# A change to a kernel

A Trainium2 kernel in raw Bass. Each change is traced through the code before it is run; then its result is given, and at the end why.

## The inputs

From the reference program:

~~~python
D_MODEL = 2048
BATCH = 1
SEQ = 256
DEPTH = 1
DEC_BATCH = 8
DEC_SEQ = 1
PAST_LEN = 2048
PAGE_SIZE = 128
D_MIX = D_MODEL
D_HGRN = D_MIX // 2
HGRN_DK = 128
HGRN_DV = 128
HGRN_HEADS = D_HGRN // HGRN_DV
D_FORGET = HGRN_HEADS * HGRN_DK
D_POOL = D_MIX - D_HGRN
POOL_WINDOWS = (2, 4, 8, 16)
N_POOL = len(POOL_WINDOWS)
D_PG = D_POOL // N_POOL
POOL_BUF = max(POOL_WINDOWS) - 1
D_IN = 2 * D_FORGET + 2 * D_HGRN + D_POOL
D_FF = -(-(8 * D_MODEL) // (3 * 256)) * 256
PLE_DIM = 256
CHUNK = 16
EPS = 1e-6
kernel_name = "hymba_hgrn2_multiscale_pool_decoder"
_drawn_inputs = setup_inputs
def setup_inputs(seed: int = 0) -> dict:
    key = jax.random.key(seed)
    ks = jax.random.split(key, 20)
    f32 = jnp.float32
    def nrm(k, shape, scale):
        return jax.random.normal(k, shape, f32) * scale
    def gain(k, shape):
        return 1.0 + 0.02 * jax.random.normal(k, shape, f32)
    return {
        'x_prompt': nrm(ks[0], (BATCH, SEQ, D_MODEL), 1.0),
        'x_sample': nrm(ks[1], (DEC_BATCH, DEC_SEQ, D_MODEL), 1.0),
        'state_hgrn': nrm(ks[2], (DEPTH, DEC_BATCH, HGRN_HEADS, HGRN_DK, HGRN_DV), 0.5),
        'state_pool': nrm(ks[3], (DEPTH, DEC_BATCH, POOL_BUF, D_POOL), 1.0),
        'p_prompt': nrm(ks[4], (DEPTH, BATCH, SEQ, PLE_DIM), 1.0),
        'p_sample': nrm(ks[5], (DEPTH, DEC_BATCH, DEC_SEQ, PLE_DIM), 1.0),
        'g_mix': gain(ks[6], (DEPTH, D_MODEL)),
        'w_in': nrm(ks[7], (DEPTH, D_MODEL, D_IN), D_MODEL ** -0.5),
        'lb_logits': nrm(ks[8], (DEPTH, D_FORGET), 0.5),
        'g_head': gain(ks[9], (DEPTH, HGRN_DV)),
        'w_pool': nrm(ks[10], (DEPTH, N_POOL, D_PG, D_PG), D_PG ** -0.5),
        'pool_scale': gain(ks[11], (DEPTH, D_POOL)),
        'w_out': nrm(ks[12], (DEPTH, D_MIX, D_MODEL), D_MIX ** -0.5),
        'g_ffn': gain(ks[13], (DEPTH, D_MODEL)),
        'w_gate_up': nrm(ks[14], (DEPTH, D_MODEL, 2 * D_FF), D_MODEL ** -0.5),
        'w_down': nrm(ks[15], (DEPTH, D_FF, D_MODEL), D_FF ** -0.5),
        'w_ple': nrm(ks[16], (DEPTH, PLE_DIM, D_MODEL), PLE_DIM ** -0.5),
        'g_ple': gain(ks[17], (DEPTH, D_MODEL)),
        'w_ple_gate': nrm(ks[18], (DEPTH, D_MODEL, D_MODEL), D_MODEL ** -0.5),
        'g_final': gain(ks[19], (D_MODEL,)),
    }
def setup_inputs(seed=0):
    import zlib
    import numpy as np
    out = dict(_drawn_inputs(seed))
    spreads = {}
    factors = {'g_head': 7.106, 'pool_scale': 5.444, 'g_ffn': 4.746, 'g_ple': 7.438, 'g_final': 2.91}
    for name, (base, spread) in spreads.items():
        noise = np.random.default_rng([zlib.crc32(name.encode()), seed]).standard_normal(out[name].shape)
        drawn = base * np.exp(spread * noise) if base else spread * noise
        out[name] = __import__('jax').numpy.asarray(drawn.astype(out[name].dtype))
    for name, factor in factors.items():
        out[name] = (out[name] * factor).astype(out[name].dtype)
    return out
~~~

## The kernel

This version passes the check below. Parts that the changes do not touch are left out, as marked.

~~~python
from contextlib import ExitStack
import numpy as np
import concourse.bass as bass
from concourse import mybir
ALU = mybir.AluOpType
ACT = mybir.ActivationFunctionType
F32 = mybir.dt.float32
F16 = mybir.dt.float16
U8 = mybir.dt.uint8
P = 128
D = 2048
KT = D // P
SEQ = 256
NSAMP = 8
TOK = SEQ + NSAMP
HEADS = 8
# ... lines 17 to 24 left out
EPS = 1e-6
LEVELS = 8
COLS = 512
BLOCK_KT = 2
TPG = COLS // P
RAW_SLOTS = 4
HL_SLOTS = 8
AHEAD = 4
WSCALE = 1024.0
NSCALE = 8.0
HSCALE = 0.25
C_N = 1.0 / (WSCALE * NSCALE)
# ... lines 37 to 39 left out
QSCALE = DK ** -0.5
# ... lines 41 to 46 left out
NVEC = sum(n for _, n in VEC_ROWS)
# ... lines 48 to 91 left out
S_IN = Stage(None, 10, 8)
OUT_GROUPS = D // COLS
S_OUT_O, S_OUT_P = [], []
for _ in range(OUT_GROUPS):
    S_OUT_O.append(Stage(S_OUT_O[-1] if S_OUT_O else S_IN, 1, 4))
S_POOL = Stage(S_OUT_O[-1], 1, 2, closed=True)
for _ in range(OUT_GROUPS):
# ... lines 99 to 107 left out
IN_KIND = ("q", "f", "v", "q", "f", "v", "g", "g", "u", "u")
IN_HALF = (0, 0, 0, 1, 1, 1, 0, 1, 0, 1)
IN_GATED = (0, 1, 3, 4, 6, 7)
IN_BLOCKS = S_IN.b_end
QUAD_AT = (17, 41)
SAMPLE_AT = (26, 38, 50, 58)
BUF_AT, U_LAST_AT, OSS_AT = 44, (73, 81), 70
RMS_AT, ROOT_AT, SAMPLE_ROOT_AT = 64, 65, 71
# ... lines 116 to 122 stand in the diff
MIX_BLOCKS += [(st, 0, j) for st in S_OUT_P for j in range(4)]
# ... lines 124 to 135 stand in the diff
        _r = _b - QUAD_AT[_c]
        if _r == 0:
            JOBS += [(f"dg_{_c}_{a}", "dve") for a in range(2)]
        elif _r in range(2, 16, 2):
            JOBS += [(f"lv_{_c}_{_r // 2 - 1}", "dve")]
        elif _r in (9, 11):
            JOBS += [(f"vt_{2 * _c + (_r - 9) // 2}", "act")]
# ... lines 143 to 160 left out
    if _b in U_LAST_AT:
# ... lines 162 to 164 left out
    if _b in O_MIX_AT:
# ... lines 166 to 168 left out
Y_AT = (4, 5, 6)
# ... lines 170 to 172 left out
Y_LAST, Y_CUT = (KT - 1) * P, (KT - 1) * P // 2
JOB = {name: n for n, (name, _) in enumerate(JOBS)}
JOB_BANKS = 4
MASKS = P + (LEVELS - 1) * (P // 2)
# ... lines 177 to 180 left out
def drain_of(name):
    return JOBS[JOB[name]][1], drained_value(JOB[name])
def build(nc, io):
    with ExitStack() as ctx:
        def sb(name, shape, dt=F32):
            return ctx.enter_context(nc.sbuf_tensor(name, shape, dt))
        def sem(name):
            return ctx.enter_context(nc.semaphore(name))
        raw = sb("raw", [P, RAW_SLOTS, BLOCK_KT * COLS])
        hi = sb("hi", [P, HL_SLOTS, BLOCK_KT * COLS], F16)
        lo = sb("lo", [P, HL_SLOTS, BLOCK_KT * COLS], F16)
        nrm = sb("nrm", [P, KT * TOK])
        mix = sb("mix", [P, KT * TOK])
        xe = sb("xe", [P, 3 * D])
        big = sb("big", [P, 6 * HEADS * TOK])
        hid = sb("hid", [P, KT * TOK])
        n_hi = nrm[:, 0:KT * TOK // 2].bitcast(F16).rearrange("p (k t) -> p k t", t=TOK)
        n_lo = nrm[:, KT * TOK // 2:].bitcast(F16).rearrange("p (k t) -> p k t", t=TOK)
        m_hi = mix[:, 0:KT * TOK // 2].bitcast(F16).rearrange("p (k t) -> p k t", t=TOK)
        m_lo = mix[:, KT * TOK // 2:].bitcast(F16).rearrange("p (k t) -> p k t", t=TOK)
        x_tok = xe[:, 0:2 * D].rearrange("p (a d) -> p a d", a=2)
        x_smp = xe[0:NSAMP, 2 * D:3 * D]
        e_all = xe[:, 0:KT * TOK].rearrange("p (k t) -> p k t", t=TOK)
        h_all = hid[:, :].rearrange("p (k t) -> p k t", t=TOK)
        def part(n):
            return big[:, n * HEADS * TOK:(n + 1) * HEADS * TOK].rearrange("p (h t) -> p h t", t=TOK)
        q_all, f_all, k_all, v_all, sg_all, u_all = (part(n) for n in range(6))
        pd_all = u_all
        FFW = FT * TOK // 2
# ... lines 210 to 216 stand in the diff
        junk = big[:, 4 * D:5 * D]
        masks_f = big[:, 5 * D:5 * D + MASKS]
        e_sq, e_ssq = mix[:, 0:TOK], mix[:, TOK:2 * TOK]
        y_tok = big[:, 0:2 * D].rearrange("p (a d) -> p a d", a=2)
        y_smp = big[0:NSAMP, 2 * D:3 * D]
        pd_hi = big[:, 0:HEADS * TOK // 2].bitcast(F16).rearrange("p (k t) -> p k t", t=TOK)
        pd_lo = big[:, HEADS * TOK // 2:HEADS * TOK].bitcast(F16).rearrange("p (k t) -> p k t", t=TOK)
        scores = mix[:, 0:1536].rearrange("p (a h t) -> p a h t", a=3, h=4)
# ... lines 225 to 240 left out
        gate_t = sb("gate_t", [P, TPG, TOK])
        a32 = sb("a32", [P, 2, TOK])
        tg32 = sb("tg32", [P, 2, TOK])
        ident = sb("ident", [P, P])
        ones = sb("ones", [P, P])
        ident16 = sb("ident16", [P, P], F16)
        masks = sb("masks", [P, MASKS], U8)
        rcnt = sb("rcnt", [P, 4, 16])
        win_sel = sb("win_sel", [NSAMP * POOL_BUF, 4, NSAMP])
        vec = sb("vec", [P, NVEC])
        gm8 = sb("gm8", [P, KT])
        gf8 = sb("gf8", [P, KT])
        gh8 = sb("gh8", [P, 1])
        ps8 = sb("ps8", [P, 8])
        lbt = sb("lbt", [P, 4, 8])
        nomlb = sb("nomlb", [P, 8])
        ss = sb("ss", [P, 3])
        rs = sb("rs", [P, 3])
        rt = sb("rt", [P, HEADS * 2])
        ss_o = sb("ss_o", [P, HEADS, 2])
        rs_o = sb("rs_o", [P, HEADS, 2])
        o_smp = sb("o_smp", [P, HEADS, NSAMP])
        o_sq = sb("o_sq", [P, HEADS, NSAMP])
        o_ms = sb("o_ms", [P, HEADS, NSAMP])
        pt_hi = sb("pt_hi", [P, 2, TOK], F16)
        pt_lo = sb("pt_lo", [P, 2, TOK], F16)
# ... lines 267 to 272 stand in the diff
        hi_done, lo_done, used = sem("hi_done"), sem("lo_done"), sem("used")
        acc_done, acc_free = sem("acc_done"), sem("acc_free")
        gate_ready = sem("gate_ready")
        job_done = sem("job_done")
        drained = {"act": sem("drained_act"), "dve": sem("drained_dve")}
        x_in = [sem("x_in0"), sem("x_in1"), sem("x_in_smp")]
        id_in, c_in, v_in, p_in, buf_in = sem("id_in"), sem("c_in"), sem("v_in"), sem("p_in"), sem("buf_in")
# ... lines 280 to 286 stand in the diff
        lev_ready, tot_ready, zero_ready = sem("lev_ready"), sem("tot_ready"), sem("zero_ready")
        sf_out = sem("sf_out")
        pool_ready, pd_hi_ready, pd_ready = sem("pool_ready"), sem("pd_hi_ready"), sem("pd_ready")
        mix_tmp, mix_hi, mix_ready = sem("mix_tmp"), sem("mix_hi"), sem("mix_ready")
        chain = sem("chain")
        esum_ready, hsq_ready, diag_ready = sem("esum_ready"), sem("hsq_ready"), sem("diag_ready")
        out_chain, ffn_chain, down_chain, gate_chain = (sem(n) for n in ("out_chain", "ffn_chain", "down_chain", "gate_chain"))
        e_rstd, e_ready, osq_ready, kv4_ready, xn_bc, rs_final = sem("e_rstd"), sem("e_ready"), sem("osq_ready"), sem("kv4_ready"), sem("xn_bc"), sem("rs_final")
        y_scaled_dve, y_scaled_act = sem("y_scaled_dve"), sem("y_scaled_act")
        rs0_ready, xn_act = sem("rs0_ready"), sem("xn_act")
        ff_ready, hg_ready, xn_o = sem("ff_ready"), sem("hg_ready"), sem("xn_o")
# ... lines 298 to 300 left out
        def y_bank(eng, name):
            eng.wait_ge(job_done, job_value(name))
# ... lines 303 to 315 left out
        def _(sp):
# ... lines 317 to 376 left out
        def _(pool):
# ... lines 378 to 380 left out
            for name, n in VEC_ROWS:
                at = VEC_AT[name][0]
                src = io[name].rearrange("a (k p) -> (a k) p", p=P) if name != "g_final" else \
# ... lines 384 to 419 left out
        def _(act):
            def split(st, i, j):
                act.wait_ge(landed[st.raw_slot(j)], 16 * st.landed(i, j))
                b = st.block(i, j)
                if not (isinstance(b, int) and b < HL_SLOTS):
                    act.wait_ge(used, b - st.hl_before(i, j) + 1)
                nc.scalar.activation(hi[:, st.hl_slot(j), :], raw[:, st.raw_slot(j), :], ACT.Copy,
                                     scale=WSCALE).then_inc(hi_done, 1)
            def gates(st, i, ns, c, j=0, reuse=False):
                for n in ns:
# ... lines 430 to 432 left out
                    nc.scalar.activation(gate_t[:, n, :], acc[:, n, 0:TOK], ACT.Sigmoid, scale=c).then_inc(gate_ready, 1)
            def group(st, i, evac, nxt=None, between=None):
                for j in range(AHEAD, st.bpg):
                    split(st, i, j)
                    if between and j == AHEAD + 1:
                        between()
                if nxt is None:
                    for j in range(AHEAD):
                        split(st, i + 1, j)
                else:
                    for j in range(min(AHEAD, nxt.bpg)):
                        split(nxt, 0, j)
# ... lines 445 to 472 stand in the diff
                    return
                dst = v_all if IN_KIND[i] == "v" else u_all
                for n in range(TPG):
                    wait_tile(act, S_IN, i, n)
                    nc.scalar.activation(dst[:, TPG * IN_HALF[i] + n, :], acc[:, n, 0:TOK], ACT.Copy, scale=C_N)\
                        .then_inc(acc_free, 1)
            def quad_part(c, r):
                if r in (9, 11):
                    name = f"vt_{2 * c + (r - 9) // 2}"
                    wait_job(name)
                    nc.scalar.activation(v_tok[:, r - 9:r - 7], wrk[:, JOB[name] % JOB_BANKS, :]
                                         .rearrange("p (h a v) -> p h a v", h=2, a=2), ACT.Copy).then_inc(drained["act"], 1)
                elif r == 16:
                    wait_job(f"cr_{c}")
                    nc.scalar.activation(scores[:, 2], wrk[:, JOB[f"cr_{c}"] % JOB_BANKS, :]
                                         .rearrange("p (h t) -> p h t", h=4), ACT.Copy).then_inc(drained["act"], 1)
                elif r in (18, 19):
                    name = f"ks_{2 * c + r - 18}"
                    wait_job(name)
                    nc.scalar.activation(k_end_tok[:, 2 * r - 36:2 * r - 34], wrk[:, JOB[name] % JOB_BANKS, :]
                                         .rearrange("p (h a v) -> p h a v", h=2, a=2), ACT.Copy).then_inc(drained["act"], 1)
                elif r in (20, 21):
# ... lines 495 to 499 left out
                    for h in range(2):
                        for a in range(2):
                            nc.scalar.activation((a32, tg32)[h][:, a, 0:P], o_ps[:, h, a, :], ACT.Square,
                                                 accum_out=ss_o[:, 2 * p + h, a:a + 1])
# ... lines 504 to 541 left out
            def square_h(i):
                for n in range(TPG):
                    act.wait_ge(acc_free, S_OUT_P[i].tile(0, n) + 1)
                    act.wait_ge(out_chain, i * TPG + (n + 1))
                    nc.scalar.activation(gate_t[:, n, :], h_all[:, i * TPG + n, :], ACT.Square).then_inc(hsq_ready, 1)
            for b in range(MIX_END):
                st, i, j = MIX_BLOCKS[b]
                if st is S_IN and j == 7:
                    evict_in(i)
                if st is S_POOL:
# ... lines 552 to 562 stand in the diff
                for c in range(QUADS):
                    quad_part(c, b - QUAD_AT[c])
                for p in range(PAIRS):
                    sample_part(p, b - SAMPLE_AT[p])
                if b in U_LAST_AT:
                    n = U_LAST_AT.index(b)
                    wait_job(f"ut_{n}")
                    nc.scalar.activation(u_last[:, n * 512:(n + 1) * 512],
                                         wrk[0:POOL_BUF + NSAMP, JOB[f"ut_{n}"] % JOB_BANKS, :], ACT.Copy)\
                        .then_inc(drained["act"], 1)
                if b == PD_HI_AT:
                    act.wait_ge(pool_ready, len(WINDOWS))
                    act.wait_ge(pd_ready, 1)
                    nc.scalar.activation(pd_hi, pd_all, ACT.Copy, scale=NSCALE).then_inc(pd_hi_ready, 1)
                if b == ROOT_AT:
                    act.wait_ge(mean_ready, 2)
                    nc.scalar.activation(rs_o[:], rs_o[:], ACT.Sqrt).then_inc(rstd_ready, 1)
                if b == SAMPLE_ROOT_AT:
                    act.wait_ge(mean_ready, 3)
                    nc.scalar.activation(o_sq[:], o_sq[:], ACT.Sqrt).then_inc(rstd_ready, 1)
# ... lines 583 to 587 left out
            for j in range(4):
                split(S_FFN, 0, j)
                for n in range(TPG):
                    wait_tile(act, S_PLE, 0, n, j)
                    nc.scalar.activation(e_all[:, TPG * j + n, :], acc[:, n, 0:TOK], ACT.Copy, scale=C_N)\
                        .then_inc(acc_free, 1)
                if j == 0:
# ... lines 595 to 601 stand in the diff
            group(S_FFN, S_FFN.groups - 1, lambda: gates(S_FFN, S_FFN.groups - 1, range(2), C_FFN), S_DOWN)
            act.wait_ge(mean_ready, 5)
            nc.scalar.activation(rstd_bc, rstd_bc, ACT.Sqrt).then_inc(rstd_ready, 1)
            with act.Fori(0, S_DOWN.groups - 1) as i:
                group(S_DOWN, i, lambda: None)
            group(S_DOWN, S_DOWN.groups - 1, lambda: None, S_GATE)
            act.wait_ge(e_ready, KT)
# ... lines 609 to 612 left out
            def y_taken(c):
                nc.scalar.activation(y_tok[:, 1, y_cols(c)], y_bank(act, f"yp_{c}_1")[:, 0:len(Y_GROUPS[c]) * P], ACT.Copy)\
                    .then_inc(drained["act"], 1)
# ... lines 616 to 629 left out
            for n, cols in enumerate((slice(0, Y_CUT), slice(Y_CUT, Y_LAST))):
# ... lines 631 to 636 left out
                if n == 1:
                    act.wait_ge(drained["act"], drain_of("yl_1")[1])
                    cols = slice(Y_CUT, D)
                act.dma_start(io["y_prompt"][0, P:SEQ, cols], y_tok[:, 1, cols]).then_inc(stored, 16)
        @block.vector
        def _(dve):
            links = [0]
            stt, ts, tt = nc.vector.scalar_tensor_tensor, nc.vector.tensor_scalar, nc.vector.tensor_tensor
            def link(ins):
                if isinstance(ins, str):
                    dve.wait_ge(drained["dve"], drain_of(ins)[1])
                    return
                links[0] += 1
                ins.then_inc(chain, 1)
                dve.wait_ge(chain, links[0])
            def split(st, i, j):
                dve.wait_ge(hi_done, st.block(i, j) + 1)
                stt(lo[:, st.hl_slot(j), :], raw[:, st.raw_slot(j), :], WSCALE, hi[:, st.hl_slot(j), :],
                    ALU.mult, ALU.subtract).then_inc(lo_done, 1)
# ... lines 656 to 664 left out
            def wait_job(name):
                dve.wait_ge(job_done, job_value(name))
            def newton(r, v, tmp):
                link(stt(tmp, r, -0.5, r, ALU.mult, ALU.mult))
                link(tt(tmp, tmp, v, ALU.mult))
                return stt(r, tmp, 1.5, r, ALU.add, ALU.mult)
            def token_rstd(name, n):
                ts(ss[:, 0:2], bank(name)[:, 0:2], 1.0 / D, EPS, ALU.mult, ALU.add)
                link(drain(ts(ss[0:NSAMP, 2:3], bank(name)[0:NSAMP, 2:3], 1.0 / D, EPS, ALU.mult, ALU.add), name))
                nc.vector.reciprocal(rs[:], ss[:]).then_inc(mean_ready, 1)
                dve.wait_ge(rstd_ready, n)
                return newton(rs[:], ss[:], rt[:, 0:3])
            def rstd_row(name, n):
                link(drain(ts(h_sq, bank(name)[:, 0:TOK], 1.0 / D, EPS, ALU.mult, ALU.add), name))
                nc.vector.reciprocal(rstd_bc, h_sq).then_inc(mean_ready, 1)
                dve.wait_ge(rstd_ready, n)
                return newton(rstd_bc, h_sq, tg32[:, 0, :])
            def drain(ins, name):
                ins.then_inc(drained["dve"], 1)
# ... lines 684 to 734 stand in the diff
                return one(x, i, n).rearrange("p a t -> p (a t)")
            def evict_in(i):
                if i not in IN_GATED:
                    return
                gate0, at = IN_GATED.index(i) * TPG, TPG * IN_HALF[i]
                for n in range(TPG):
# ... lines 741 to 746 left out
                    else:
                        dst, scale = (q_all, C_N * QSCALE) if IN_KIND[i] == "q" else (sg_all, C_N)
                        stt(dst[:, k, :], acc[:, n, 0:TOK], scale, gate_t[:, n, :], ALU.mult, ALU.mult).then_inc(acc_free, 1)
# ... lines 750 to 776 left out
            def sample_halves(c):
# ... lines 778 to 783 left out
                src = [x[:, hs, SEQ:TOK].unsqueeze(3).to_broadcast([P, 4, NSAMP, 2]) for x in (k_all, v_all)]
# ... lines 785 to 890 left out
            def out_tiles(st, i):
                for n in range(TPG):
                    wait_tile(dve, st, 0, n)
                    h = h_all[:, i * TPG + n, :]
                    stt(h, acc[:, n, 0:TOK], C_N, h, ALU.mult, ALU.add).then_inc(acc_free, 1)
            def out_sums(i):
                for n in range(TPG):
                    dve.wait_ge(hsq_ready, i * TPG + (n + 1))
                    dve.wait_ge(out_chain, i * TPG + (TPG + n))
                    tt(h_ssq, h_ssq, gate_t[:, n, :], ALU.add).then_inc(out_chain, 1)
            for b in range(MIX_END):
# ... lines 902 to 904 left out
                if st in S_OUT_O and j == 3:
                    if st is S_OUT_O[0]:
                        dve.wait_ge(drained["act"], drain_of(f"xt_{KT - 1}")[1])
                    out_tiles(st, S_OUT_O.index(st))
                if st is S_POOL:
                    pooled(j)
                if st in S_OUT_P and j == 3 and st is not S_OUT_P[-1]:
                    dve.wait_ge(acc_free, st.tile(0, 0))
                    out_tiles(st, S_OUT_P.index(st))
# ... lines 914 to 924 stand in the diff
                    wait_job("sb")
                    drain(nc.vector.tensor_copy(sb_sum[:].rearrange("p k b -> p (k b)"), bank("sb")[:, 0:64]), "sb")
                if b in WINDOW_AT:
                    window(WINDOW_AT.index(b))
                if b == U_LAST_AT[1]:
                    sample_windows()
                if b == RMS_AT:
                    dve.wait_ge(drained["act"], drain_of(f"o_{PAIRS - 1}")[1])
                    link(ts(ss_o[:], ss_o[:], 1.0 / P, EPS, ALU.mult, ALU.add))
                    nc.vector.reciprocal(rs_o[:], ss_o[:]).then_inc(mean_ready, 1)
                if b == ROOT_AT + 1:
                    dve.wait_ge(rstd_ready, 3)
                    link(newton(rs_o[:], ss_o[:], rt[:].rearrange("p (h a) -> p h a", a=2)))
                if b == OSS_AT - 1:
                    dve.wait_ge(drained["dve"], drain_of(f"os_{PAIRS - 1}")[1])
                    tt(o_sq[:], o_smp[:], o_smp[:], ALU.mult).then_inc(osq_ready, 1)
                if b == SAMPLE_ROOT_AT + 1:
                    dve.wait_ge(rstd_ready, 4)
# ... lines 943 to 974 left out
            ts(diag_smp, ident[0:NSAMP, 0:NSAMP], rs[0:NSAMP, 2:3], None, ALU.mult).then_inc(diag_ready, 1)
            split(S_FFN, 0, 1)
            wait_job("hb")
            for k in range(KT + 2):
                if k < KT:
                    if k in (4, 8):
                        split(S_FFN, 0, 1 + k // 4)
                    if k >= 4:
                        dve.wait_ge(n_ready, k - 3)
# ... lines 984 to 990 stand in the diff
                    tt(n_lo[:, k - 2, :], ntmp(k - 2), n_hi[:, k - 2, :], ALU.subtract).then_inc(n_ready, 1)
            def evac_ffn(i):
                for n in range(2):
                    dve.wait_ge(gate_ready, i * 2 + (SIG_FFN + n + 1))
                    stt(tg32[:, n, :], acc[:, n, 0:TOK], C_FFN, gate_t[:, n, :], ALU.mult, ALU.mult).then_inc(acc_free, 1)
                dve.wait_ge(acc_free, S_FFN.tile(i, 2))
                for n in range(2):
                    wait_tile(dve, S_FFN, i, 2 + n)
                    stt(a32[:, n, :], acc[:, 2 + n, 0:TOK], C_FFN, tg32[:, n, :], ALU.mult, ALU.mult).then_inc(acc_free, 1)
                dve.wait_ge(acc_free, S_FFN.tile(i, 4))
                fh = ff_hi[:, bass.ds(i * 2, 2), :]
                ts(fh, a32[:], 1.0, None, ALU.mult).then_inc(ffn_chain, 1)
                dve.wait_ge(ffn_chain, i + 1)
                tt(ff_lo[:, bass.ds(i * 2, 2), :], a32[:], fh, ALU.subtract).then_inc(ff_ready, 1)
            def square_e(i):
                e = tile_of(e_all, i, 0) if isinstance(i, int) else e_all[:, bass.ds(i, 1)].rearrange("p a t -> p (a t)")
                tt(e_sq, e, e, ALU.mult).then_inc(esum_ready, 1)
                dve.wait_ge(esum_ready, i * 2 + 1)
                tt(e_ssq, e_ssq, e_sq, ALU.add).then_inc(esum_ready, 1)
# ... lines 1010 to 1103 left out
        def _(pe):
            mm = nc.tensor.matmul
            def stream(st, i, x_hi, x_lo, ready=None, layout=None, sigmoid_frees=False, woven=None):
                for j in range(st.bpg):
                    pe.wait_ge(lo_done, st.block(i, j) + 1)
                    if ready:
                        ready(j)
                    small = woven(j) if woven else iter(())
                    narrow = st.one_tile(i)
                    for n in (j // 2,) if narrow else range(TPG):
                        if j == 0 or st.closed or (narrow and j % 2 == 0):
                            t = st.tile(i, n, j)
                            if sigmoid_frees:
                                pe.wait_ge(gate_ready, t - (S_GATE.t0 - SIG_GATE) - (TPG - 1))
                            elif not (isinstance(t, int) and t < TPG):
                                pe.wait_ge(acc_free, t - (TPG - 1))
                        out = acc[:, n, 0:TOK]
                        for kk in range(8 if narrow else BLOCK_KT):
                            at, kt = layout(j, n, kk) if layout else (kk * COLS + n * P, BLOCK_KT * j + kk)
                            if narrow:
                                at, kt = kk * P, 8 * (j % 2) + kk
                            wh = hi[:, st.hl_slot(j), at:at + P]
                            wl = lo[:, st.hl_slot(j), at:at + P]
                            first = kk == 0 and (j == 0 or st.closed)
                            final = kk == BLOCK_KT - 1 and (j == st.bpg - 1 or st.closed)
                            if narrow:
                                first, final = kk == 0 and j % 2 == 0, kk == 7 and j % 2 == 1
                            mm(out, wh, x_hi[:, kt, :], start=first, stop=False)
                            next(small, None)
                            mm(out, wh, x_lo[:, kt, :], start=False, stop=False)
                            next(small, None)
                            last = mm(out, wl, x_hi[:, kt, :], start=False, stop=final)
                            if narrow:
                                if kk == 7:
                                    last.then_inc(used, 1)
                            elif kk == BLOCK_KT - 1:
                                if n == TPG - 1:
                                    last.then_inc(used, 1)
                                elif final:
                                    last.then_inc(acc_done, 1)
                            next(small, None)
                    for _ in small:
                        pass
            def job(name):
                n = JOB[name]
# ... lines 1149 to 1176 stand in the diff
                for n in range(8):
                    at = 16 * (p % 2) + 4 * (n % 4)
                    last = nc.tensor.transpose(out[:, n * P:(n + 1) * P],
                                               kv_wide[p // 2][:, n // 4, at:at + 4, :].rearrange("p c r -> p (c r)"),
                                               ident16[:])
                    if n == 7:
                        last.then_inc(job_done, 1)
                    yield
            def prompt_v(p):
                out = job(f"vt_{p}")
                for n in range(4):
                    last = nc.tensor.transpose(out[:, n * P:(n + 1) * P],
                                               v_all[:, 2 * p + n // 2, (n % 2) * P:(n % 2 + 1) * P], ident[:])
                    if n == 3:
                        last.then_inc(job_done, 1)
                    yield
            def outer(p, bs):
                if bs[0] == 0:
                    pe.wait_ge(drained["act"], drain_of(f"kv_{p}")[1])
# ... lines 1196 to 1312 left out
            def last_u(n):
                pe.wait_ge(acc_free, (9 + n) * TPG)
                out = job(f"ut_{n}")
                for k in range(4):
                    last = nc.tensor.transpose(out[0:POOL_BUF + NSAMP, k * P:(k + 1) * P],
                                               u_all[:, 4 * n + k, SEQ - POOL_BUF:TOK], ident[:])
                    if k == 3:
                        last.then_inc(job_done, 1)
                    yield
            def sample_sums():
                out = job("oss")
                pe.wait_ge(osq_ready, 1)
                mm(out[:, 0:64], ones[:], o_sq[:].rearrange("p h b -> p (h b)"), start=True, stop=True).then_inc(job_done, 1)
                yield
            def o_features(j):
                out = job(f"ot_{j}")
                pe.wait_ge(xn_o, 4 * (j + 1))
                for n in range(4):
                    last = nc.tensor.transpose(out[:, n * P:(n + 1) * P], o_tok[:, 2 * j + n // 2, n % 2, :], ident[:])
# ... lines 1332 to 1343 stand in the diff
                yield
# ... lines 1345 to 1353 stand in the diff
                for c in range(QUADS):
                    yield from quad_jobs(c, b - QUAD_AT[c])
                for p in range(PAIRS):
                    yield from sample_jobs(p, b - SAMPLE_AT[p])
                if b == BUF_AT:
                    yield from buffer_sums()
# ... lines 1360 to 1367 left out
            def out_ready(j):
                if j == 0:
                    pe.wait_ge(drained["dve"], drain_of("ot_1")[1])
                    pe.wait_ge(mix_ready, 2)
                if j == 2:
                    pe.wait_ge(drained["dve"], drain_of(f"ot_{PAIRS - 1}")[1])
            for i, st in enumerate(S_OUT_O):
                stream(st, 0, m_hi, m_lo, ready=out_ready if i == 0 else None,
                       woven=lambda j: in_jobs(IN_BLOCKS + 4 * i + j))
# ... lines 1377 to 1423 left out
            stream(S_GATE, S_GATE.groups - 1, n_hi, n_lo, sigmoid_frees=True,
                   woven=lambda j: y_transposes(Y_AT.index(j)) if j in Y_AT else iter(()))
# ... lines 1426 to 1446 left out
def _constants():
    s, t = np.arange(P)[:, None], np.arange(P)[None, :]
    masks = [s == t]
# ... lines 1450 to 1452 left out
    masks = np.concatenate(masks, 1).astype(np.float32)
# ... lines 1454 to 1462 left out
def kernel(**inputs):
# ... lines 1464 to 1466 left out
    arrays, io = {}, {}
    given = {n: np.ascontiguousarray(inputs[n]) for n in _INS} | _constants()
    for name, a in given.items():
        arrays[f"in_{name}_dram"] = a
        io[name] = nc.dram_tensor(f"in_{name}_dram", a.shape, mybir.dt.from_np(a.dtype), kind="ExternalInput").ap()
    for name, shape in _OUTS:
        io[name] = nc.dram_tensor(f"out_{name}_dram", shape, F32, kind="ExternalOutput").ap()
# ... lines 1474 to 1476 left out
~~~

## The check

Each version is built for the chip and then run in the instruction-level simulator with its race detector on. The run must end, and the outputs must be finite and agree with the reference within bounds. A version can fail by a data race, a semaphore race, a deadlock, NaN or inf, wrong values, a read of memory that it has not written, or a refusal by the build. The simulator fills memory that was never written with NaN and refuses most reads of bytes that still belong to an earlier tile.

## Change 1, to the kernel above

~~~diff
--- before.py
+++ after.py
@@ -116,7 +116,11 @@
 O_NORM_AT, O_MIX_AT, SAMPLE_MIX_AT = (66, 67, 69, 71), (68, 70, 72, 74), 74
 WINDOW_AT = (75, 77, 82, 84)
 PD_HI_AT, PD_LO_AT = 86, 88
-X_AT = 8
+X_AT, PT_AT, EXP_AT, CONST_AT = 8, 16, 2, 4
+IDLE_MMS = (24, 16, 8, 16)
+HALF_D = D // 2
+EARLY_SPLITS = (2, 4, 8, 12, 14)
+X_SCALED = 5
 MIX_BLOCKS = [(S_IN, b // 8, b % 8) for b in range(IN_BLOCKS)]
 MIX_BLOCKS += [(st, 0, j) for st in S_OUT_O for j in range(4)]
 MIX_BLOCKS += [(S_POOL, 0, j) for j in range(2)]
@@ -124,12 +128,11 @@
 MIX_END = len(MIX_BLOCKS)
 POOL_AT = IN_BLOCKS + 4 * OUT_GROUPS
 MIX_BLOCKS += [(S_PLE, 0, j) for j in range(4)]
-JOBS = [("vec", "dve")]
+JOBS = [("xs", "dve"), ("xq", "dve"), ("vec", "dve")]
 JOBS += [(f"n1_{k}", "dve") for k in range(KT)]
-JOBS += [(f"pt_{k}", "dve") for k in range(2)]
 for _b in range(MIX_END):
-    if _b == X_AT:
-        JOBS += [("xs", "act")]
+    if _b == PT_AT:
+        JOBS += [(f"pt_{k}", "dve") for k in range(2)]
     if _b in range(X_AT, X_AT + KT // 2):
         JOBS += [(f"xt_{2 * (_b - X_AT) + _n}", "act") for _n in range(2)]
     for _c in range(QUADS):
@@ -210,7 +213,6 @@
         ff_hi = big[:, 0:FFW].bitcast(F16).rearrange("p (k t) -> p k t", t=TOK)
         ff_lo = big[:, FFW:2 * FFW].bitcast(F16).rearrange("p (k t) -> p k t", t=TOK)
         xn_tok = big[:, 0:2 * D].rearrange("p (a d) -> p a d", a=2)
-        xn_smp = big[0:NSAMP, 2 * D:3 * D]
         ple_tok = big[:, 3 * D:3 * D + 2 * PLE].rearrange("p (a d) -> p a d", a=2)
         ple_smp = big[0:NSAMP, 3 * D + 2 * PLE:3 * D + 3 * PLE]
         vec_rows = big[0:NVEC, 3 * D + 3 * PLE:3 * D + 3 * PLE + P]
@@ -267,6 +269,12 @@
         h_sq, h_ssq = a32[:, 0, :], a32[:, 1, :]
         rstd_bc = gate_t[:, TPG - 1, :]
         diag, diag_smp = tg32[:, 0, 0:SEQ], tg32[0:NSAMP, 1, 0:NSAMP]
+        ss10, rs10, nt10 = (gate_t[:, n, 0:2 + NSAMP] for n in range(3))
+        sq_act, sq_dve = gate_t[:, 3, 0:2], gate_t[:, 3, 8:10]
+        xs_sq = mix[:, 0:KT * NSAMP].rearrange("p (k b) -> p k b", b=NSAMP)
+        xs_n = mix[:, KT * NSAMP:2 * KT * NSAMP].rearrange("p (k b) -> p k b", b=NSAMP)
+        xs_ssq = mix[:, 2 * KT * NSAMP:2 * KT * NSAMP + NSAMP]
+        idle16 = hi[:, HL_SLOTS - 1, 0:TOK]
         acc = ctx.enter_context(nc.psum_tensor("acc", [P, TPG, 512], F32))
         wrk = ctx.enter_context(nc.psum_tensor("wrk", [P, JOB_BANKS, 512], F32))
         landed = [sem(f"landed{s}") for s in range(RAW_SLOTS)]
@@ -280,7 +288,7 @@
         state_in = [sem("state_in0"), sem("state_in1")]
         state_out = [sem("state_out0"), sem("state_out1")]
         stored, buf_stored = sem("stored"), sem("buf_stored")
-        const_ready = sem("const_ready")
+        const_ready, idle_ready, xq_ready, ns_ready = sem("const_ready"), sem("idle_ready"), sem("xq_ready"), sem("ns_ready")
         sq_ready, mean_ready, rstd_ready, xn_ready = sem("sq_ready"), sem("mean_ready"), sem("rstd_ready"), sem("xn_ready")
         n_hi_ready, n_ready = sem("n_hi_ready"), sem("n_ready")
         q16_ready, s_hi_ready, s_lo_ready = sem("q16_ready"), sem("s_hi_ready"), sem("s_lo_ready")
@@ -445,28 +453,33 @@
                 evac()
             def wait_job(name):
                 act.wait_ge(job_done, job_value(name))
+            act.dma_start(ident[:], io["c_ident"]).then_inc(id_in, 16)
             act.dma_start(x_smp, io["x_sample"][:, 0, :]).then_inc(x_in[2], 16)
-            act.dma_start(ident[:], io["c_ident"]).then_inc(id_in, 16)
             act.wait_ge(const_ready, 1)
-            for n, a in enumerate((2, 0, 1)):
+            nc.scalar.activation(rs[:], ss[:], ACT.Sqrt)
+            for a in range(2):
                 act.wait_ge(x_in[a], 16)
-                if n:
-                    act.wait_ge(sq_ready, n)
-                m, src = (NSAMP, x_smp) if a == 2 else (P, x_tok[:, a, :])
-                nc.scalar.activation(junk[0:m, :], src, ACT.Square, accum_out=ss[0:m, a:a + 1]).then_inc(sq_ready, 1)
+                if a:
+                    act.wait_ge(sq_ready, a)
+                nc.scalar.activation(junk[:, 0:HALF_D], x_tok[:, a, 0:HALF_D], ACT.Square, accum_out=sq_act[:, a:a + 1])\
+                    .then_inc(sq_ready, 1)
             act.wait_ge(mean_ready, 1)
-            nc.scalar.activation(rs[:], rs[:], ACT.Sqrt).then_inc(rstd_ready, 1)
+            nc.scalar.activation(rs10, rs10, ACT.Sqrt).then_inc(rstd_ready, 1)
+            split(S_IN, 0, 0)
             act.wait_ge(rs0_ready, 1)
-            nc.scalar.activation(xn_tok[:, 1, :], x_tok[:, 1, :], ACT.Copy, scale=rs[:, 1:2]).then_inc(xn_act, 1)
-            split(S_IN, 0, 0)
+            def x_scaled(c):
+                cols = slice(c * COLS, (c + 1) * COLS)
+                nc.scalar.activation(xn_tok[:, 1, cols], x_tok[:, 1, cols], ACT.Copy, scale=rs10[:, 1:2]).then_inc(xn_act, 1)
+            x_scaled(1)
             act.wait_ge(const_ready, 2)
             for k in range(KT):
-                if k % 4 == 2 and k > 4:
-                    split(S_IN, 0, k // 4)
+                if k in EARLY_SPLITS:
+                    split(S_IN, 0, EARLY_SPLITS.index(k) + 1)
+                if k in (2, 4):
+                    x_scaled(k // 2 + 1)
                 wait_job(f"n1_{k}")
-                nc.scalar.activation(n_hi[:, k, :], wrk[:, JOB[f"n1_{k}"] % JOB_BANKS, 0:TOK], ACT.Copy,
+                nc.scalar.activation(n_hi[:, k, 0:SEQ], wrk[:, JOB[f"n1_{k}"] % JOB_BANKS, 0:SEQ], ACT.Copy,
                                      scale=gm8[:, k:k + 1]).then_inc(n_hi_ready, 1)
-            nc.scalar.activation(lbt[:, 1, :], lbt[:, 0, :], ACT.Exp).then_inc(rstd_ready, 1)
             def evict_in(i):
                 if i in IN_GATED:
                     gates(S_IN, i, range(TPG), C_N)
@@ -552,11 +565,11 @@
                     pooled(j)
                 if st in S_OUT_P and j == 3 and st is not S_OUT_P[-1]:
                     square_h(S_OUT_P.index(st))
-                split(*MIX_BLOCKS[b + AHEAD])
-                if b == X_AT:
-                    wait_job("xs")
-                    nc.scalar.activation(h_all[:, :, SEQ:TOK], wrk[:, JOB["xs"] % JOB_BANKS, 0:KT * NSAMP]
-                                         .rearrange("p (k b) -> p k b", b=NSAMP), ACT.Copy).then_inc(drained["act"], 1)
+                if b + AHEAD > len(EARLY_SPLITS):
+                    split(*MIX_BLOCKS[b + AHEAD])
+                if b == EXP_AT:
+                    act.wait_ge(const_ready, 3)
+                    nc.scalar.activation(lbt[:, 1, :], lbt[:, 0, :], ACT.Exp).then_inc(rstd_ready, 1)
                 if b in range(X_AT, X_AT + KT // 2):
                     for n in range(2):
                         x_tile(2 * (b - X_AT) + n)
@@ -595,7 +608,7 @@
                     act.wait_ge(mean_ready, 4)
                     nc.scalar.activation(rs[:], rs[:], ACT.Sqrt).then_inc(rstd_ready, 1)
                 for k in ((), range(0, 2), range(2, 6), range(6, KT))[j]:
-                    act.wait_ge(xn_ready, 2 + k + 1)
+                    act.wait_ge(xn_ready, X_SCALED + k + 1)
                     nc.scalar.activation(n_hi[:, k, :], ntmp(k), ACT.Copy).then_inc(n_hi_ready, 1)
             with act.Fori(0, S_FFN.groups - 1) as i:
                 group(S_FFN, i, lambda: gates(S_FFN, i, range(2), C_FFN))
@@ -684,51 +697,80 @@
                 return name
             def bank(name):
                 return wrk[:, JOB[name] % JOB_BANKS, :]
+            nc.vector.memset(idle16, 0.0).then_inc(idle_ready, 1)
             nc.vector.memset(ones[:], 1.0)
-            nc.vector.memset(ss[:], 1.0).then_inc(const_ready, 1)
-            dve.wait_ge(sq_ready, 3)
-            link(ts(ss[:], ss[:], 1.0 / D, EPS, ALU.mult, ALU.add))
-            nc.vector.reciprocal(rs[:], ss[:]).then_inc(mean_ready, 1)
-            dve.wait_ge(rstd_ready, 1)
-            newton(rs[:], ss[:], rt[:, 0:3]).then_inc(rs0_ready, 1)
-            dve.wait_ge(rs0_ready, 1)
-            dve.wait_ge(x_in[2], 16)
-            dve.wait_ge(x_in[0], 16)
-            ts(xn_smp, x_smp, rs[0:NSAMP, 2:3], None, ALU.mult).then_inc(xn_ready, 1)
-            ts(xn_tok[:, 0, :], x_tok[:, 0, :], rs[:, 0:1], None, ALU.mult).then_inc(xn_ready, 1)
+            nc.vector.memset(ss[:], 1.0)
+            nc.vector.memset(ss10, 1.0).then_inc(const_ready, 1)
+            dve.wait_ge(const_ready, 1)
+            def half_squares(a):
+                dve.wait_ge(x_in[a], 16)
+                x = x_tok[:, a, HALF_D:]
+                link(nc.vector.tensor_tensor_reduce(junk[:, HALF_D:], x, x, 1.0, 0.0, ALU.mult, ALU.add, sq_dve[:, a:a + 1]))
+            wait_job("xs")
+            x_s = h_all[:, :, SEQ:TOK]
+            link(drain(nc.vector.tensor_copy(x_s, bank("xs")[:, 0:KT * NSAMP].rearrange("p (k b) -> p k b", b=NSAMP)), "xs"))
+            link(tt(xs_sq, x_s, x_s, ALU.mult))
+            nc.vector.reduce_sum(xs_ssq, xs_sq.rearrange("p k b -> p b k"), axis=mybir.AxisListType.X).then_inc(xq_ready, 1)
+            half_squares(0)
+            wait_job("xq")
+            drain(ts(ss10[:, 2:], bank("xq")[:, 0:NSAMP], 1.0 / D, EPS, ALU.mult, ALU.add), "xq")
+            half_squares(1)
+            dve.wait_ge(sq_ready, 2)
+            link(tt(ss10[:, 0:2], sq_act, sq_dve, ALU.add))
+            link(ts(ss10[:, 0:2], ss10[:, 0:2], 1.0 / D, EPS, ALU.mult, ALU.add))
+            dve.wait_ge(drained["dve"], drain_of("xq")[1])
+            nc.vector.reciprocal(rs10, ss10).then_inc(mean_ready, 1)
             wait_job("vec")
             drain(nc.vector.tensor_copy(vec[:], bank("vec")[:, 0:NVEC]), "vec")
-            dve.wait_ge(drained["dve"], 1)
+            dve.wait_ge(drained["dve"], drain_of("vec")[1])
             def v(name):
                 at, n = VEC_AT[name]
                 return vec[:, at:at + n]
-            ts(gf8[:], v("g_ffn"), NSCALE, None, ALU.mult)
-            ts(gh8[:], v("g_head"), NSCALE, None, ALU.mult)
-            ts(ps8[:], v("pool_scale"), NSCALE * C_N, None, ALU.mult)
-            link(ts(gm8[:], v("g_mix"), NSCALE, None, ALU.mult))
-            tt(lbt[:, 0, :], v("lb_logits"), v("lb_logits"), ALU.subtract).then_inc(const_ready, 1)
+            ts(gm8[:], v("g_mix"), NSCALE, None, ALU.mult).then_inc(const_ready, 1)
             dve.wait_ge(const_ready, 2)
+            link(tt(xs_n, x_s, gm8[:].unsqueeze(2).to_broadcast([P, KT, NSAMP]), ALU.mult))
+            dve.wait_ge(rstd_ready, 1)
+            newton(rs10, ss10, nt10).then_inc(rs0_ready, 1)
+            dve.wait_ge(rs0_ready, 1)
+            def x_scaled(a, c):
+                cols = slice(c * COLS, (c + 1) * COLS)
+                ts(xn_tok[:, a, cols], x_tok[:, a, cols], rs10[:, a:a + 1], None, ALU.mult).then_inc(xn_ready, 1)
+            for a in range(2):
+                x_scaled(a, 0)
+            link(tt(xs_n, xs_n, rs10[:, 2:].unsqueeze(1).to_broadcast([P, KT, NSAMP]), ALU.mult))
+            link(nc.vector.tensor_copy(n_hi[:, :, SEQ:TOK], xs_n))
+            tt(n_lo[:, :, SEQ:TOK], xs_n, n_hi[:, :, SEQ:TOK], ALU.subtract).then_inc(ns_ready, 1)
+            x_scaled(0, 1)
             split(S_IN, 0, 0)
             for k in range(KT):
-                if k % 4 == 2 and k > 4:
-                    split(S_IN, 0, k // 4)
+                if k in EARLY_SPLITS:
+                    split(S_IN, 0, EARLY_SPLITS.index(k) + 1)
+                if k in (2, 4):
+                    x_scaled(0, k // 2 + 1)
                 dve.wait_ge(n_hi_ready, k + 1)
-                drain(stt(n_lo[:, k, :], bank(f"n1_{k}")[:, 0:TOK], gm8[:, k:k + 1], n_hi[:, k, :],
+                drain(stt(n_lo[:, k, 0:SEQ], bank(f"n1_{k}")[:, 0:SEQ], gm8[:, k:k + 1], n_hi[:, k, 0:SEQ],
                           ALU.mult, ALU.subtract), f"n1_{k}")
-            dve.wait_ge(rstd_ready, 2)
-            dve.wait_ge(c_in, 48)
-            nc.vector.tensor_copy(ident16[:], ident[:])
-            link(nc.vector.tensor_copy(masks[:], masks_f))
-            link(nc.vector.reciprocal(lbt[:, 2, :], lbt[:, 1, :]))
-            link(tt(lbt[:, 2, :], lbt[:, 1, :], lbt[:, 2, :], ALU.mult))
-            link(tt(lbt[:, 0, :], lbt[:, 2, :], lbt[:, 2, :], ALU.subtract))
-            link(ts(lbt[:, 3, :], lbt[:, 0, :], -1.0, 1.0, ALU.mult, ALU.add))
-            ts(nomlb[:], lbt[:, 3, :], -1.0, None, ALU.mult)
-            for k in range(2):
-                wait_job(f"pt_{k}")
-                link(ts(pt_hi[:, k, :], bank(f"pt_{k}")[:, 0:TOK], NSCALE, None, ALU.mult))
-                drain(stt(pt_lo[:, k, :], bank(f"pt_{k}")[:, 0:TOK], NSCALE, pt_hi[:, k, :],
-                          ALU.mult, ALU.subtract), f"pt_{k}")
+            def vectors():
+                ts(gf8[:], v("g_ffn"), NSCALE, None, ALU.mult)
+                ts(gh8[:], v("g_head"), NSCALE, None, ALU.mult)
+                ts(ps8[:], v("pool_scale"), NSCALE * C_N, None, ALU.mult)
+                tt(lbt[:, 0, :], v("lb_logits"), v("lb_logits"), ALU.subtract).then_inc(const_ready, 1)
+            def constants():
+                dve.wait_ge(rstd_ready, 2)
+                dve.wait_ge(c_in, 48)
+                nc.vector.tensor_copy(ident16[:], ident[:])
+                link(nc.vector.tensor_copy(masks[:], masks_f))
+                link(nc.vector.reciprocal(lbt[:, 2, :], lbt[:, 1, :]))
+                link(tt(lbt[:, 2, :], lbt[:, 1, :], lbt[:, 2, :], ALU.mult))
+                link(tt(lbt[:, 0, :], lbt[:, 2, :], lbt[:, 2, :], ALU.subtract))
+                link(ts(lbt[:, 3, :], lbt[:, 0, :], -1.0, 1.0, ALU.mult, ALU.add))
+                link(ts(nomlb[:], lbt[:, 3, :], -1.0, None, ALU.mult))
+            def ple_tokens():
+                for k in range(2):
+                    wait_job(f"pt_{k}")
+                    link(ts(pt_hi[:, k, :], bank(f"pt_{k}")[:, 0:TOK], NSCALE, None, ALU.mult))
+                    drain(stt(pt_lo[:, k, :], bank(f"pt_{k}")[:, 0:TOK], NSCALE, pt_hi[:, k, :],
+                              ALU.mult, ALU.subtract), f"pt_{k}")
             def one(x, i, n=0):
                 return x[:, bass.ds(i * TPG + n, 1)]
             def tile_of(x, i, n):
@@ -914,11 +956,18 @@
                     out_sums(S_OUT_P.index(st))
                 for c in range(QUADS):
                     quad_update(c, b - QUAD_AT[c])
-                split(*MIX_BLOCKS[b + AHEAD])
+                if b + AHEAD > len(EARLY_SPLITS):
+                    split(*MIX_BLOCKS[b + AHEAD])
                 for c in range(QUADS):
                     quad_rest(c, b - QUAD_AT[c])
                 for p in range(PAIRS):
                     sample_rest(p, b - SAMPLE_AT[p])
+                if b == 0:
+                    vectors()
+                if b == CONST_AT:
+                    constants()
+                if b == PT_AT:
+                    ple_tokens()
                 if b in (24, 48):
                     sample_halves(b // 24 - 1)
                 if b == BUF_AT:
@@ -984,7 +1033,7 @@
                     n_part = stt(ntmp(k), h_all[:, k, :], gf8[:, k:k + 1], bank("hb")[:, 0:TOK], ALU.mult, ALU.mult)
                     n_part.then_inc(xn_ready, 1)
                     if k == KT - 1:
-                        dve.wait_ge(xn_ready, 2 + KT)
+                        dve.wait_ge(xn_ready, X_SCALED + KT)
                         drain(nc.vector.memset(e_ssq, 0.0), "hb")
                 if k >= 2:
                     dve.wait_ge(n_hi_ready, KT + k - 1)
@@ -1149,28 +1198,58 @@
                 if n >= JOB_BANKS:
                     pe.wait_ge(drained[JOBS[n - JOB_BANKS][1]], drained_value(n - JOB_BANKS))
                 return wrk[:, n % JOB_BANKS, :]
-            def tokens_to_features(out, src, smp, k):
-                for a in range(2):
-                    nc.tensor.transpose(out[:, a * P:(a + 1) * P], src[:, a, k * P:(k + 1) * P], ident[:])
-                return nc.tensor.transpose(out[:, SEQ:TOK], smp[:, k * P:(k + 1) * P], ident[0:NSAMP, 0:NSAMP])
+            def idle_matmuls(n):
+                for _ in range(n):
+                    mm(wrk[:, JOB_BANKS - 1, 0:TOK], idle16[:, 0:P], idle16, start=True, stop=True)
+            pe.wait_ge(idle_ready, 1)
+            idle_matmuls(IDLE_MMS[0])
             pe.wait_ge(id_in, 16)
+            pe.wait_ge(x_in[2], 16)
+            out = job("xs")
+            for k in range(KT):
+                last = nc.tensor.transpose(out[:, k * NSAMP:(k + 1) * NSAMP], x_smp[:, k * P:(k + 1) * P],
+                                           ident[0:NSAMP, 0:NSAMP])
+            last.then_inc(job_done, 1)
+            idle_matmuls(IDLE_MMS[1])
+            pe.wait_ge(const_ready, 1)
+            pe.wait_ge(xq_ready, 1)
+            mm(job("xq")[:, 0:NSAMP], ones[:], xs_ssq, start=True, stop=True).then_inc(job_done, 1)
+            idle_matmuls(IDLE_MMS[2])
             pe.wait_ge(v_in, 16 * len(VEC_ROWS))
             nc.tensor.transpose(job("vec")[:, 0:NVEC], vec_rows, ident[0:NVEC, 0:NVEC]).then_inc(job_done, 1)
-            pe.wait_ge(xn_ready, 2)
-            pe.wait_ge(xn_act, 1)
-            def n_transposes(c):
-                for k in range(4 * c, 4 * c + 4):
-                    tokens_to_features(job(f"n1_{k}"), xn_tok, xn_smp, k).then_inc(job_done, 1)
-            n_transposes(0)
+            idle_matmuls(IDLE_MMS[3])
+            def n_features(k):
+                out = job(f"n1_{k}")
+                if k % 4 == 0:
+                    pe.wait_ge(xn_ready, 2 + k // 4)
+                    pe.wait_ge(xn_act, k // 4)
+                nc.tensor.transpose(out[:, 0:P], xn_tok[:, 0, k * P:(k + 1) * P], ident[:])
+                yield
+                nc.tensor.transpose(out[:, P:SEQ], xn_tok[:, 1, k * P:(k + 1) * P], ident[:]).then_inc(job_done, 1)
+                yield
+            for k in range(4):
+                for _ in n_features(k):
+                    pass
+            def first_ready(j):
+                if j == 0:
+                    pe.wait_ge(ns_ready, 1)
+                pe.wait_ge(drained["dve"], drain_of(f"n1_{2 * j + 1}")[1])
             def first_jobs(j):
-                if j < 3:
-                    n_transposes(j + 1)
-                if j == 3:
-                    pe.wait_ge(p_in, 32)
-                    for k in range(2):
-                        tokens_to_features(job(f"pt_{k}"), ple_tok, ple_smp, k).then_inc(job_done, 1)
-                pe.wait_ge(drained["dve"], drain_of(f"n1_{2 * j + 1}")[1])
-            stream(S_IN, 0, n_hi, n_lo, ready=first_jobs)
+                for k in (2 * j + 4, 2 * j + 5):
+                    if k < KT:
+                        yield from n_features(k)
+            stream(S_IN, 0, n_hi, n_lo, ready=first_ready, woven=first_jobs)
+            def ple_features():
+                pe.wait_ge(p_in, 32)
+                outs = [job(f"pt_{k}") for k in range(2)]
+                for k, out in enumerate(outs):
+                    for a in range(2):
+                        nc.tensor.transpose(out[:, a * P:(a + 1) * P], ple_tok[:, a, k * P:(k + 1) * P], ident[:])
+                        yield
+                for k, out in enumerate(outs):
+                    nc.tensor.transpose(out[:, SEQ:TOK], ple_smp[:, k * P:(k + 1) * P], ident[0:NSAMP, 0:NSAMP])\
+                        .then_inc(job_done, 1)
+                yield
             def sample_kv(p):
                 pe.wait_ge(kv4_ready, p // 2 + 1)
                 out = job(f"kv_{p}").bitcast(F16)
@@ -1332,12 +1411,6 @@
                     if n == 3:
                         last.then_inc(job_done, 1)
                     yield
-            def x_samples():
-                out = job("xs")
-                for k in range(KT):
-                    last = nc.tensor.transpose(out[:, k * NSAMP:(k + 1) * NSAMP], x_smp[:, k * P:(k + 1) * P],
-                                               ident[0:NSAMP, 0:NSAMP])
-                last.then_inc(job_done, 1)
             def x_features(k):
                 out = job(f"xt_{k}")
                 nc.tensor.transpose(out[:, 0:P], x_tok[:, 0, k * P:(k + 1) * P], ident[:])
@@ -1345,9 +1418,8 @@
                 nc.tensor.transpose(out[:, P:SEQ], x_tok[:, 1, k * P:(k + 1) * P], ident[:]).then_inc(job_done, 1)
                 yield
             def in_jobs(b):
-                if b == X_AT:
-                    x_samples()
-                    yield
+                if b == PT_AT:
+                    yield from ple_features()
                 if b in range(X_AT, X_AT + KT // 2):
                     for n in range(2):
                         yield from x_features(2 * (b - X_AT) + n)
~~~

### Trace

**Step 1. Hunks, in order.**
- Constants: `PT_AT` 16, `EXP_AT` 2, `CONST_AT` 4, `IDLE_MMS`, `EARLY_SPLITS`, `X_SCALED` 5.
- `JOBS`: xs, xq, vec, n1_0..15 come first, all drained by dve. pt_0 and pt_1 move to block 16.
- `xn_smp` goes. New aliases: `ss10`, `rs10`, `nt10`, `sq_act`, `sq_dve` in `gate_t`; `xs_sq`, `xs_n`, `xs_ssq` in `mix`; `idle16` in `hi` slot 7.
- Semaphores `idle_ready`, `xq_ready`, `ns_ready` are added.
- ACT: half squares, `x_scaled` chunks, five early splits, Exp at b=2, xs drain removed.
- DVE: sample norm, half squares, `vectors`, `constants`, `ple_tokens` moved into the block loop; FFN thresholds move from 2 to `X_SCALED`.
- PE: idle matmuls, xs and xq first, n1 transposes woven, pt woven at 16.

**Step 2. Job numbering.** xs=0, xq=1, vec=2, n1_k=3+k, xt=19..34, pt=35,36. dve drains: xs 1, xq 2, vec 3, n1_k 4+k. PE issues xs, xq, vec, n1 in that order, one `job_done` increment each. In `in_jobs`, `if b == PT_AT` precedes the other woven work, matching the list, where pt is appended first at block 16. The one-bank shift of later jobs is absorbed by `JOB[name] % JOB_BANKS`.

**Step 3. Do the idle matmuls collide in PSUM or SBUF?** They write bank 3. Until n1_0 (job 3) no job uses bank 3, and n1_0 follows on the same PE queue, where the Trainium skill says matmuls complete in program order. `idle16` is `hi[:, 7, 0:264]`, memset under `idle_ready`. The next writer of slot 7 is the split of block 7 at b=3. On ACT that comes after `wait_job(f"n1_{k}")` for k=15, whose increment PE makes after every idle matmul. No collision.

**Step 4. Opening values.** DVE memsets idle16, ones, ss and ss10, with `const_ready` on the last. VectorE is a strict FIFO, and nothing later on DVE touches ss before ACT's warm-up Sqrt. ACT waits for `const_ready` 1 before reading `ss`; PE waits for it before using `ones`. `sq_act` columns 0 and 1 come from the two ACT accumulators, `sq_dve` from the two linked reductions. DVE's `sq_ready, 2` covers both ACT ones. `junk` is split at `HALF_D`, so the engines write disjoint halves. `ss10[:, 2:]` is the all-partition sum from xq, and `drain_of("xq")` is waited before the reciprocal. All ten columns are written in every partition.

**Step 5. Sample chain.** PE waits `x_in[2]` and `id_in`, then puts 16 transposes of 8 columns into bank 0 (128 columns). DVE's copy is linked through `drained` 1; `xs_sq` is linked, and `reduce_sum` signals `xq_ready`. `gm8` is guarded by `const_ready` 2, `rs10` by `rs0_ready`. Broadcasts: `gm8` [P,16,1] and `rs10[:,2:]` [P,1,8] both go to [P,16,8]. The result is x·8g·r, split into n_hi and n_lo columns 256..263; PE waits `ns_ready` at j=0. ACT and DVE later write only 0:256 there. Shapes and order hold.

**Step 6. Are the chunk counts right?** `xn_ready` goes x_scaled(0,0)=1, (1,0)=2, (0,1)=3, k=2 gives 4, k=4 gives 5. PE asks for 2+k//4: 2, 3, 4, 5 at k=0, 4, 8, 12. `xn_act` asks 0, 1, 2, 3 and ACT gives 1 before the loop, 2 at k=2, 3 at k=4. In the FFN the total before its first increment is 5, matching `X_SCALED + k + 1` and `X_SCALED + KT`.

**Step 7. Can the weaving deadlock?** Splits 1..5 fall at k=2, 4, 8, 12, 14 on both engines.
- j=0 needs lo_done 1 and n1_1 drained; n1_0..3 are issued before the stream. It issues n1_4, 5.
- j=1 needs lo_done 2 (k=2) and n1_3.
- j=2 needs lo_done 3 (k=4, split before that tile) and n1_5; issues n1_8, 9.
- j=4 needs lo_done 5 (k=12, reached after n1_11, issued at j=3) and n1_9.
- j=5 needs lo_done 6 (k=14, after n1_13, issued at j=4) and n1_11; issues n1_14, 15.
- j=6 needs lo_done 7: block 6 is split at b=2, since 2+4 > 5; blocks 4 and 5 are skipped at b=0, 1.

Every awaited job is issued one trip earlier. Blocks 4 and 5 reuse raw slots 0 and 1; the loader's waits are left out, but DVE finishes lo for blocks 0 and 1 at k≤2, so those refills do not depend on k=12. No cycle appears.

**Step 8. n1 banks.** ACT reads bank (3+k)%4, then DVE waits `n_hi_ready, k + 1` before reading it. PE reuses the bank only after the dve drain of job n-4. No two engines share a bank.

**Step 9. Late constants.** `vectors` at b=0 gives `const_ready` 3; ACT's Exp at b=2 gives `rstd_ready` 2 (Sqrt was 1); `constants` at b=4 waits for that. Group 0 is kind q; lbt is first needed by f at b=15. Root waits 3 and 4 keep their counts. `masks_f` at 10240..10815 overlaps sg and u, both evicted after b=50, so b=4 is early enough.

**Step 10. Does the delayed ple transpose read overwritten bytes?** `ple_tok` is big columns 6144..6655, `ple_smp` 6656..6911. Parts are 2112 wide: k is 4224..6335, v 6336..8447. By b=16 group 1 wrote k heads 0-3 (4224..5279) only; head 7, which overlaps, waits for group 4. v heads 0-3 (6336..7391) do overlap, evicted at b=23 after `wait_tile` on group 2. PE's group 2 `acc_done` comes at its j=7, after the pt transposes woven in j=0, drained by `for _ in small`. The call for groups 1-9 is left out; the printed `IN_BLOCKS + 4 * i + j` form agrees with that numbering. The bytes are intact.

**Step 11. Temporary lifetimes.** `gate_t` is rewritten by ACT from b=7, after n1_12 required `xn_ready` 5, DVE's last read of rs10. `xs_*` lie in mix columns 0..263, under `scores`, which is written only after ACT has drained the last xt tile. h_all's sample columns are written earlier than before, by DVE, which is also the later `out_tiles` user; the xt tiles fill the other columns. The alias lines 225-240 are left out and carry no weight here.

**Step 12. Operand legality.** `tensor_tensor_reduce` has SBUF inputs and an fp32 accumulator; the Trainium skill does not name that builder's argument order, so this is a residual doubt. xq is a [128,128] by [128,8] fp32 product within one bank; the idle product is 264 columns. GpSimd touches none of this.

**Step 13. Weighing.** No certain or possible fault was found. The riskiest new access is the pt transpose of `ple_tok` at block 16, closed by the group 2 tile wait before v is evicted. Next is idle16 in slot 7, closed by `wait_job`. Remaining doubt lies in hidden waits on renumbered semaphores and the reduction call. A pass is expected.

Verdict before the run: it passes the check (chance of passing: 80 in 100).

### Result

The version passed the check. It also gave the right result on a Trainium2 chip.

## Why change 1 passed

A near version failed with a data race:

~~~text
RaceCondition: Single-core race (core 0)
WRITE(gate_t) without proper synchronization with prior op READ(gate_t) which is Activation instruction #3, but this WRITE is only synchronized with Activation instructions through #0.
Prior Instruction I-764 : ACT Activation wait:S[const_ready]>=1 out=[dt.float32@gate_t_set+264:[[1056, 128], [1, 10]]] in=[dt.float32@gate_t_set:[[1056, 128], [1, 10]], 0, 1, 0] func=ActivationFunctionType.Sqrt 
[cut]
~~~

From that version to this one (the hunks that bear on the fault; 7 others are left out):

~~~diff
--- before.py
+++ after.py
@@ -455,5 +457,5 @@
             act.dma_start(x_smp, io["x_sample"][:, 0, :]).then_inc(x_in[2], 16)
             act.wait_ge(const_ready, 1)
-            nc.scalar.activation(rs10, ss10, ACT.Sqrt)
+            nc.scalar.activation(rs[:], ss[:], ACT.Sqrt)
             for a in range(2):
                 act.wait_ge(x_in[a], 16)
~~~

The place most easily broken is ACT's warm-up `nc.scalar.activation(rs[:], ss[:], ACT.Sqrt)`. It carries no increment and runs before the first half-square, so no wait of DVE's is tied to its own completion. It stays right because it touches only `ss` and `rs`. Both come back into use in the printed `token_rstd`, far later, after DVE has waited on later ACT increments such as `sq_ready` 2 and `rstd_ready` 1.

In the near version the line was `nc.scalar.activation(rs10, ss10, ACT.Sqrt)`. The message shows exactly this read: gate_t, 10 columns, Sqrt, Activation instruction #3. It does not print the other side. That is likely `drain(ts(ss10[:, 2:], ...), "xq")`: it overlaps the ten columns, and DVE reaches it after waits on PE jobs, `x_in[0]` and its own links, with no wait on ACT past the start. The later writes to `ss10[:, 0:2]` and `rs10` come after `dve.wait_ge(sq_ready, 2)`, which ACT's in-order queue puts behind the warm-up. `sq_dve` lies in other bytes.

The deciding rule, that a write needs a semaphore path from the earlier read on another engine, is in the message; the Trainium skill agrees that engines run in parallel and synchronize only through semaphores. Whether the near version would misbehave on a chip is not run.

The trace in hindsight. Step 4 is the deciding place: it follows `ss` through the warm-up, but names no later writer of `ss` or `rs` and never asks why `ss10` would be unsafe there, so the risk closes only partly. Step 5 is false in "ACT and DVE later write only 0:256 there": the FFN stage writes `n_hi[:, k, :]` and `n_lo[:, k - 2, :]`, all 264 columns; the claim holds for the n1 loop. Step 7 is false in "Every awaited job is issued one trip earlier": trip j≥2 awaits `n1_{2j+1}`, issued at trip j-2, so n1_5 of trip 2 comes from trip 0. Step 2's numbering past n1 and steps 7, 10 and 11 lean partly on left-out lines. The pass settles, in the simulator and in the chip run, the doubt about the reduction call.

To carry over. When a change adds a warm-up instruction that increments nothing, list the next writer of each byte it reads, and the next reader or writer of each byte it writes, and find the wait or explicit drain that puts that access behind the warm-up, for instance a wait on the increment of a later compute instruction of the same queue (the increment of a DMA or a nop alone does not show it).
